# A change to a kernel

A Trainium2 kernel in raw Bass. Each change is traced through the code before it is run; then its result is given, and at the end why.

## The inputs

From the reference program:

~~~python
D_MODEL = 1024
BATCH = 1
SEQ = 256
DEPTH = 1
HEAD_DIM = 64
D_MIX = D_MODEL
MOBA_HEADS = (D_MIX // 2) // HEAD_DIM
NSA_HEADS = (D_MIX // 2) // HEAD_DIM
NSA_KV_GROUPS = 2
MOBA_BLOCK = 256
MOBA_TOPK = 3
MOBA_QCHUNK = 32
NSA_CMP_LEN = 32
NSA_CMP_STRIDE = 16
NSA_CMP_HIDDEN = 256
NSA_SLC_BLOCK = 64
NSA_SLC_TOPN = 16
NSA_WINDOW = 512
NSA_QCHUNK = 64
NSA_N_GATES = 3
REL_BUCKETS = 32
REL_MAX_EXACT = REL_BUCKETS // 2
REL_MAX_DIST = 128
N_BIAS_HEADS = MOBA_HEADS + NSA_HEADS
D_FF = 2816
RMS_EPS = 1e-6
PROJ_SIZES = (MOBA_HEADS * HEAD_DIM,) * 3 + (NSA_HEADS * HEAD_DIM,) + (NSA_KV_GROUPS * HEAD_DIM,) * 6 + (NSA_HEADS * NSA_N_GATES,)
D_IN_PROJ = sum(PROJ_SIZES)
PROJ_SPLITS = tuple(int(s) for s in np.cumsum(PROJ_SIZES)[:-1])
DEPTH_2 = 2
CHUNK = 64
N_MEM = 256
MIX_WIDTH = (D_MODEL * 3) // 4
N_MIX_HEADS = MIX_WIDTH // HEAD_DIM
MEM_WIDTH = D_MODEL - MIX_WIDTH
N_MEM_HEADS = MEM_WIDTH // HEAD_DIM
DECAY_LORA = 64
AAA_LORA = 64
GATE_LORA = 128
def setup_inputs(seed=0):
    out = dict(first_inputs(seed))
    for name, value in second_inputs(seed + 1).items():
        if name != "x":
            out[name + "_2"] = value
    return out
def setup_inputs(seed=0):
    import zlib
    import numpy as np
    out = dict(_drawn_inputs(seed))
    spreads = {}
    factors = {'norm_mix': 2.929,
     'cmp_pos_k': 4.331,
     'norm_ffn2': 2.804,
     'rwkv_w_up_2': 8.0,
     'rwkv_k_k_2': 4.895,
     'rwkv_k_a_2': 2.915,
     'rwkv_lnx_g_2': 8.0,
     'rwkv_lnx_b_2': 8.0}
    for name, (base, spread) in spreads.items():
        noise = np.random.default_rng([zlib.crc32(name.encode()), seed]).standard_normal(out[name].shape)
        drawn = base * np.exp(spread * noise) if base else spread * noise
        out[name] = __import__('jax').numpy.asarray(drawn.astype(out[name].dtype))
    for name, factor in factors.items():
        out[name] = (out[name] * factor).astype(out[name].dtype)
    return out
~~~

## The kernel

This version passes the check below. Parts that the changes do not touch are left out, as marked.

~~~python
import math
from contextlib import ExitStack
import numpy as np
import concourse.bass as bass
from concourse import mybir
F32 = mybir.dt.float32
F32R = mybir.dt.float32r
ALU = mybir.AluOpType
ACT = mybir.ActivationFunctionType
AX = mybir.AxisListType
NT = 256
DM = 1024
NF = 22
NRAW, NHI, NLO = 3, 4, 3
UW = 2048
BIG = 1e30
ALPHA = 4.0 ** 0.25
DECAY = math.exp(-0.5)
C_ID, C_KEEP, C_CEN, C_BLK = 0, 128, 256, 384
C_MLT, C_MLE, C_LEV, C_SCAN, C_I64, C_STK, C_END = 514, 578, 642, 1026, 1282, 1346, 1376
C_SEL = C_END
C_SPREAD = C_SEL + 192
C_TRI = C_SPREAD + 768
C_ONES = C_TRI + 128
C_ALL = C_ONES + 128
V_MU, V_W0, V_A0, V_KK, V_KA, V_RK, V_PK, V_PV, V_LG, V_LB, V_END = 0, 20, 26, 32, 38, 44, 50, 66, 82, 88, 94
def unit_kinds():
    ffn = [True] * 33
    mixer1 = [True] * 6 + [False, True] * 4 + [True] * 6
    rwkv = [True] * 11 + [True] * 4
    sb = [True] * 10 + [True] * 4
    return ffn + mixer1 + ffn + [True] * 2 + ffn + rwkv + ffn + ffn + sb + ffn
KINDS = unit_kinds()
NU = len(KINDS)
SPLIT_NO = [sum(KINDS[:u]) for u in range(NU)]
# ... lines 36 to 42 stand in the diff
        if t == "f1" and j == 0:
            order += [("g", 2), ("g", 3), ("d", 0)]
        else:
            order += [("g", 2 * j + 2), ("d", j), ("g", 2 * j + 3)]
    return order + [("g", NF - 2), ("g", NF - 1), ("d", NF // 2 - 2), ("d", NF // 2 - 1)]
class Rehearsal:
    real = False
    def same(self, *args, **kw):
        return self
    matmul = transpose = activation = tensor_tensor = tensor_scalar = scalar_tensor_tensor = same
    tensor_copy = tensor_reduce = tensor_tensor_reduce = tensor_tensor_scan = reciprocal = same
    memset = dma_start = then_inc = preload_act_table_set = same
class Signal:
    def __init__(self, sem):
        self.sem, self.n, self.count = sem, 0, {}
    def inc(self, *event, by=1):
        self.n += by
        assert self.count.setdefault(event, self.n) == self.n, event
        return self.sem, by
    def after(self, *event):
        return self, event
class Stream:
    def __init__(self, engine, real):
        self.e, self.real, self.passed, self.hi, self.lo = engine, real, {}, 0, 0
    def wait_ge(self, signal, event):
        if not self.real:
            return
        value = signal.count[event]
        if self.passed.get(id(signal), 0) < value:
            self.passed[id(signal)] = value
            self.e.wait_ge(signal.sem, value)
class Space:
    pass
def ar(k, at, n, shape=None, **sizes):
    v = k.AR[:, at:at + n]
    return v if shape is None else v.rearrange(shape, **sizes)
def tiles_and_signals(nc, ctx, k):
    def sb(name, shape, dt=F32):
        return ctx.enter_context(nc.sbuf_tensor(name, shape, dt))
    k.signals = []
    def sig(name):
        k.signals.append(Signal(ctx.enter_context(nc.semaphore("s_" + name))))
        return k.signals[-1]
    k.raw = [sb(f"raw{i}", [128, UW]) for i in range(NRAW)]
    k.whi = [sb(f"whi{i}", [128, UW], F32R) for i in range(NHI)]
    k.wlo = [sb(f"wlo{i}", [128, UW], F32R) for i in range(NLO)]
    k.x = sb("x", [128, 2, DM])
    k.xt = sb("xt", [128, 8, 2, 2, 128], F32R)
    k.hhi = sb("hh", [128, 3, NT], F32R)
    k.hlo = sb("hl", [128, 3, NT], F32R)
    k.gb = sb("gb", [128, 2, DM])
    k.cs = sb("cs", [128, C_END])
    k.vc = sb("vc", [128, V_END])
    k.tri = sb("tri", [128, 256], F32R)
    k.sm = sb("sm", [128, 256])
    k.AR = sb("AR", [128, 20992])
    k.P = [ctx.enter_context(nc.psum_tensor(f"P{i}", [128, 512], F32)) for i in range(8)]
    k.XC = ar(k, 16896, 2048, "p (a n) -> p a n", a=2)
    k.dist = nc.dram_tensor("by_distance", (16, 128, 512), F32).ap()
    k.s_raw = [sig(f"raw{i}") for i in range(NRAW)]
    k.s_x = [sig("x0"), sig("x1")]
    k.s_gn = [sig("gn0"), sig("gn1")]
    k.s_col = [sig("col0"), sig("col1")]
    k.s_part = [[sig(f"part{u}{s}") for s in range(2)] for u in range(2)]
    k.s_id, k.s_vec, k.s_cst, k.s_base, k.s_rel = (
        sig(n) for n in ("id", "vec", "cst", "base", "rel"))
    k.s_dist, k.s_bias, k.s_hank, k.s_w2, k.s_mem = (sig(n) for n in ("dist", "bias", "hank", "w2", "mem"))
    k.s_dup = [sig(f"dup{i}") for i in range(8)]
    k.s_gup, k.s_lora, k.s_sel, k.s_tri, k.s_out = (sig(n) for n in ("gup", "lora", "sel", "tri", "out"))
    k.s_tb, k.s_tt = sig("tb"), sig("tt")
    k.s_hi, k.s_lo, k.s_used = sig("hi"), sig("lo"), sig("used")
    k.s_tr, k.s_xh, k.s_xl = sig("tr"), sig("xh"), sig("xl")
    k.s_sl, k.s_hf, k.s_hh, k.s_hl, k.s_dn = (sig(n) for n in ("sl", "hf", "hh", "hl", "dn"))
    k.s_gh = sig("gh")
    k.s_sq, k.s_var, k.s_rt, k.s_xn = (sig(n) for n in ("sq", "var", "rt", "xn"))
    k.s_res, k.s_mean, k.s_al = sig("res"), sig("mean"), sig("al")
    k.s_ea, k.s_ev = sig("ea"), sig("ev")
    k.s_pe, k.s_po = sig("pe"), sig("po")
    k.s_dv, k.s_ac = sig("dv"), sig("ac")
    k.s_as, k.s_am, k.s_ax, k.s_at, k.s_cv, k.s_cc, k.s_ap = (
        sig(n) for n in ("as", "am", "ax", "at", "cv", "cc", "ap"))
    k.s_an = sig("an")
    k.s_c0, k.s_c1 = sig("c0"), sig("c1")
    k.s_z, k.s_na, k.s_ln, k.s_lk, k.s_zz, k.s_ze, k.s_zx, k.s_zp = (
# ... lines 127 to 163 stand in the diff
    return k.whi[n % NHI], k.wlo[n % NLO]
def mm(pe, o, l, r, start=True, stop=True):
    return pe.e.matmul(o, l, r, start=start, stop=stop, skip_group_check=True)
def mm3(pe, o, ah, al, bh, bl, start, stop):
    mm(pe, o, ah, bh, start, False)
    mm(pe, o, ah, bl, False, False)
    return mm(pe, o, al, bh, False, stop)
def tr(k, pe, o, i):
    return pe.e.transpose(o, i, k.cs[:, C_ID:C_ID + 128])
QUARTERS = ((0, 0), (0, 1), (1, 0), (1, 1))
def turn_tensor(k, pe, t, src, need, quarters=QUARTERS, banks=(4, 5, 6, 7)):
    pe.wait_ge(*k.s_id.after())
    for n, (a, g) in enumerate(quarters):
        for w in need(a, g):
            pe.wait_ge(*w)
        for j in range(4):
            last = tr(k, pe, k.P[banks[n]][:, j * 128:(j + 1) * 128], src(a, 4 * g + j))
        last.then_inc(*k.s_tr.inc(t, a, g))
def turned(k, b, a, g):
    return (k.P[b][:, :].rearrange("p (k n) -> p k n", k=4), k.xt[:, 4 * g:4 * g + 4, a, 0, :],
            k.xt[:, 4 * g:4 * g + 4, a, 1, :])
def turn_scalar(k, act, t, used, quarters=QUARTERS, banks=(4, 5, 6, 7)):
    if used is not None:
        act.wait_ge(*k.s_used.after(used))
    for n, (a, g) in enumerate(quarters):
        pv, oh, _ = turned(k, banks[n], a, g)
        act.wait_ge(*k.s_tr.after(t, a, g))
        act.e.activation(oh, pv, ACT.Copy).then_inc(*k.s_xh.inc(t, a, g))
def turn_vector(k, dve, t, quarters=QUARTERS, banks=(4, 5, 6, 7)):
    for n, (a, g) in enumerate(quarters):
        pv, oh, ol = turned(k, banks[n], a, g)
        dve.wait_ge(*k.s_xh.after(t, a, g))
        dve.e.tensor_tensor(ol, pv, oh.bitcast(F32), ALU.subtract).then_inc(*k.s_xl.inc(t, a, g))
def wait_turned(k, pe, t, g=None):
    for a in range(2):
        for h in range(2) if g is None else (g,):
            pe.wait_ge(*k.s_xl.after(t, a, h))
def tiles(t):
    return lambda a, j: t[:, a, j * 128:(j + 1) * 128]
def halves(signal, t):
    return lambda a, g: [signal.after(t, a, g)]
FIRST, SECOND = ((0, 0), (0, 1)), ((1, 0), (1, 1))
class Rms:
    def __init__(self, k, t, scale, sums, gain, free=None):
# ... lines 208 to 275 left out
def norm_vector(k, dve, norm, turn=True, low=-1):
# ... lines 277 to 280 left out
    lo_to(k, dve, low)
# ... lines 282 to 288 left out
def norm_scalar(k, act, norm, first, between, middle, then):
    norm.scalar(act, 0)
    hi_to(k, act, first)
    turn_scalar(k, act, norm.t, None, FIRST, (4, 5))
    hi_to(k, act, between)
    norm.scalar(act, 1)
    hi_to(k, act, middle)
    turn_scalar(k, act, norm.t, None, SECOND, (6, 7))
    hi_to(k, act, then)
# ... lines 298 to 302 left out
def first_tensor(k, pe, t, u, n, parts=LEAD_PARTS):
    wh, _ = weights(k, u)
    pe.wait_ge(*k.s_hi.after(u))
# ... lines 306 to 335 left out
def lead_scalar(k, act, t, u, n, cross, scale=1.0):
    act.wait_ge(*k.s_used.after(u))
    for s in range(2):
        _, low = lead_parts(k, n, s)
        act.e.activation(cross[:, s, :].rearrange("p (a t) -> p a t", a=2), low, ACT.Copy,
# ... lines 341 to 367 left out
def load_gains(k, q, name, rows):
    for j, r in enumerate(rows):
        src = bass.AP(k.gains.tensor, r * DM, [[0, 128], [1, DM]])
        q.e.dma_start(gains_tile(k, name)[:, j, :], src).then_inc(*k.s_gn[j].inc(name, by=16))
# ... lines 372 to 394 left out
def gate_bank(t, f, s):
# ... lines 396 to 398 left out
    old = q - len(banks)
    if old >= 0:
        return b, (t, 3 + old // 2, old % 2)
# ... lines 402 to 415 left out
def wide_scalar(k, act, event, b, cross, scale=1.0):
    act.e.activation(cross.rearrange("p (a t) -> p a t", a=2), wide_parts(k, b)[1], ACT.Copy,
# ... lines 418 to 442 left out
def ffn_tensor(k, pe, t, U, lead=None, filler=None, between=None):
# ... lines 444 to 487 left out
def ffn_scalar(k, act, t, U, filler=None):
    for n, (kind, f) in enumerate(ORDER[t]):
        u = U + n
        if n < len(ORDER[t]) - 1:
            hi_to(k, act, u + (2 if t == "f1" and n < 3 else 3))
        if kind == "g":
# ... lines 494 to 510 left out
            act.e.activation(hh, k.HF[:, f % 2, :].rearrange("p (a t) -> p a t", a=2), ACT.Copy).then_inc(*k.s_hh.inc(t, f))
# ... lines 512 to 516 left out
def ffn_vector(k, dve, t, U, filler=None):
    for n, (kind, f) in enumerate(ORDER[t]):
        u = U + n
        if n < len(ORDER[t]) - 1:
            lo_to(k, dve, u + 2)
# ... lines 522 to 554 left out
    per = 8 // n_units
# ... lines 556 to 561 left out
def out_tensor(k, pe, u, n, first, part, of=(0, 1), hs=(0, 1)):
# ... lines 563 to 587 left out
class Attention:
# ... lines 589 to 613 left out
    def sums_tensor(self, pe, i, need):
# ... lines 615 to 620 left out
        for a in range(2):
            for j, (o, s) in enumerate(parts[a]):
                last = mm(pe, k.P[h.get("sums", self.OB)[a]][:, c:c + 64], self.Pt[r][:, o:o + 128], h["v"](s), j == 0,
# ... lines 624 to 660 left out
    def scalar(self, act, i):
# ... lines 662 to 674 left out
        if 1 <= i <= self.n and (i - 1) % 3 == 0:
# ... lines 676 to 680 left out
            act.e.activation(self.Pt[r][:, 0:w], k.P[self.rp[j % len(self.rp)]][:, 0:w],
                             ACT.Copy).then_inc(*k.s_cc.inc(name, j))
# ... lines 683 to 792 left out
def pair_copy_scalar(k, act, i):
# ... lines 794 to 796 left out
    act.e.activation(k.PT[0], k.P[4][:, 0:384], ACT.Copy).then_inc(*k.s_c0.inc("mixer", i))
# ... lines 798 to 814 left out
def pairs_high_scalar(k, act, lot):
    b, j = PAIR_LOTS[lot]
    act.e.activation(k.xt[:, j:j + 2, :, 0, :], pairs_to_tiles(k, b), ACT.Copy).then_inc(*k.s_xh.inc("mixer", lot))
# ... lines 818 to 830 left out
def bias_scalar(k, act, j):
    if j == 8:
        act.wait_ge(*k.s_hank.after(1))
        for a in range(2):
            c = 159 - 128 * a
            act.e.activation(k.CB[:, :, a, :], k.HANK[:, :, c:c + 225:16], ACT.Copy).then_inc(*k.s_ea.inc("cb", a))
def bias_pool(k, pool):
    pool.wait_ge(*k.s_ev.after("dist"))
    for i in range(16):
        pool.wait_ge(*k.s_used.after(U_FFN1 + 3 + i))
        pool.e.dma_start(k.dist[:, 8 * i:8 * i + 8, :], k.VALS.unsqueeze(1).to_broadcast([16, 8, 512])).then_inc(
            *k.s_dist.inc(i, by=16))
    n, m = 511, 128 * 512
    pool.wait_ge(*k.s_dist.after(15))
    for i in range(4):
        pool.wait_ge(*k.s_used.after(U_FFN1 + 19 + i))
        pool.e.dma_start(k.BIAS[:, 4 * i:4 * i + 4, :],
                         bass.AP(k.dist.tensor, 4 * i * m + 127, [[n, 128], [m, 4], [1, 256]])).then_inc(*k.s_bias.inc(i, by=16))
    for i in range(2):
        pool.wait_ge(*k.s_used.after(U_FFN1 + 23 + i))
        pool.e.dma_start(k.HANK[:, 4 * i:4 * i + 4, :],
                         bass.AP(k.dist.tensor, (8 + 4 * i) * m + 127, [[n, 128], [m, 4], [1, 384]])).then_inc(*k.s_hank.inc(i, by=16))
CL_BANK, CL_COL = (5, 2), (0, 384)
CT_STEPS = (3, 4, 5, 6)
def compress_tensor(k, pe, s, half):
    u = U_MIX + 6 + 2 * (2 * s + half)
    w = k.raw[u % NRAW]
    pe.wait_ge(*k.s_raw[u % NRAW].after(u))
# ... lines 859 to 949 left out
def cmp_scalar(k, act, step):
# ... lines 951 to 953 left out
    if step in CT_STEPS:
        q = CT_STEPS.index(step)
        act.wait_ge(*k.s_pe.after("ct", q))
        act.e.activation(k.CT[0:15, q * 512:(q + 1) * 512], k.P[5][0:15, :], ACT.Copy).then_inc(*k.s_ea.inc("ct", q))
# ... lines 958 to 968 left out
    U, at = U_MIX, (i, half)
# ... lines 970 to 1007 left out
    U = U_MIX
# ... lines 1009 to 1057 left out
def mixer_scalar(k, act):
    U, P = U_MIX, k.P
    def head_cols_out(u, b, t, scale, n):
        act.wait_ge(*k.s_used.after(u))
        act.e.activation(t, to_tiles(k, b), ACT.Copy, scale=scale).then_inc(*k.s_ea.inc("qk", n))
    for n in range(3):
        lead_scalar(k, act, "mx", U + n, n, k.mx_cross[n], 0.125 if n == 2 else 1.0)
        hi_to(k, act, U + 3 + n)
# ... lines 1066 to 1069 left out
    hi_to(k, act, U + 7)
    for i in range(13):
# ... lines 1072 to 1100 left out
        if i == 8:
            for a in range(2):
                act.wait_ge(*k.s_used.after(U + 15))
                act.e.activation(k.VA[:, a, :], P[a][:, :], ACT.Copy).then_inc(*k.s_ea.inc("va", a))
# ... lines 1105 to 1107 left out
        hi_to(k, act, U + {1: 11, 2: 13, 3: 14, 4: 15, 6: 16, 7: 17, 8: 18, 10: 19}.get(i, 0))
    act.wait_ge(*k.s_ap.after("mixer", 11))
    pairs_high_scalar(k, act, "moba 1")
    hi_to(k, act, U + 21)
# ... lines 1112 to 1123 left out
def mixer_vector(k, dve):
    U, P = U_MIX, k.P
    lo_to(k, dve, U + 2)
    for n, out in enumerate((k.KV, k.KSW, k.QB[:, 0:2, :])):
        lead_vector(k, dve, "mx", n, k.mx_cross[n], out, 0.125 if n == 2 else 1.0)
        lo_to(k, dve, U + 3 + n)
# ... lines 1130 to 1134 left out
    for i in range(13):
        if i < 12:
            pair_maxima_vector(k, dve, i)
        if i == 0:
            lo_to(k, dve, U + 7)
# ... lines 1140 to 1164 left out
        lo_to(k, dve, U + {1: 9, 2: 11, 3: 13, 4: 14, 5: 15, 7: 16, 8: 17, 11: 18}.get(i, 0))
    pairs_low_vector(k, dve, "moba 1")
    lo_to(k, dve, U + 20)
def mixer_pool(k, pool):
    pool.wait_ge(*k.s_ea.after("cb", 1))
    pool.e.dma_start(k.W2, k.w2[:, :]).then_inc(*k.s_w2.inc(by=16))
    pool.wait_ge(*k.s_tt.after("mx", 0, 1))
    for s in range(2):
        pool.e.dma_start(k.X2[64:128, s, 0, 0:255], k.KV[0:64, s, 1:256]).then_inc(*k.s_dup[4 + 2 * s].inc(by=16))
        pool.e.dma_start(k.X2[0:64, s, 1, :], k.KV[64:128, s, :]).then_inc(*k.s_dup[5 + 2 * s].inc(by=16))
# ... lines 1175 to 1177 left out
    for i, (dst, s) in enumerate(((k.KS2, 0), (k.KW2, 1))):
        pool.wait_ge(*k.s_tt.after("mx", 1, s))
        pool.e.dma_start(dst[64:128, 0, :], k.KSW[0:64, s, :]).then_inc(*k.s_dup[2 * i].inc(by=16))
        pool.e.dma_start(dst[0:64, 1, :], k.KSW[64:128, s, :]).then_inc(*k.s_dup[2 * i + 1].inc(by=16))
# ... lines 1182 to 1211 left out
def mem_scalar(k, act, norm):
    turn_scalar(k, act, "mem", None, QUARTERS[0:3], (4, 5, 6))
    norm.scalar(act, 0)
    hi_to(k, act, U_FFN3)
    turn_scalar(k, act, "mem", U_FFN2 + 32, QUARTERS[3:4], (7,))
    norm.scalar(act, 1)
    hi_to(k, act, U_FFN3 + 1)
    for a in range(2):
        act.wait_ge(*k.s_used.after(U_MEM))
        act.e.activation(k.MV[:, a, :], k.P[a][:, 0:256], ACT.Copy).then_inc(*k.s_ea.inc("mv", a))
# ... lines 1222 to 1224 left out
    act.e.activation(k.MK, k.P[2][:, :].rearrange("p (j m) -> p j m", j=2), ACT.Copy).then_inc(*k.s_ea.inc("mk"))
    hi_to(k, act, U_FFN3 + 2)
    turn_scalar(k, act, norm.t, None, SECOND, (6, 7))
    hi_to(k, act, U_FFN3 + 3)
def mem_vector(k, dve, norm):
# ... lines 1230 to 1233 left out
    lo_to(k, dve, U_MEM + 1)
# ... lines 1235 to 1238 left out
    lo_to(k, dve, U_FFN3)
    turn_vector(k, dve, norm.t, FIRST, (4, 5))
    lo_to(k, dve, U_FFN3 + 1)
# ... lines 1242 to 1265 left out
def rwkv_tiles(k):
    k.S = S = [ar(k, 1536 * i, 1536) for i in range(13)]
# ... lines 1268 to 1279 left out
    k.recall, k.rpr = mem_heads(k, k.MQ), k.raw[U_BORROWED % NRAW][:, 1536:2048]
# ... lines 1281 to 1288 left out
    k.BB = pairs(k.raw[U_BORROWED % NRAW][:, 0:1536])
# ... lines 1290 to 1302 left out
def shifted_scalar(k, act, n):
# ... lines 1304 to 1308 left out
    else:
        act.wait_ge(*k.s_used.after(U_RWKV + n))
    act.wait_ge(*k.s_po.after("om"))
    for s in range(2):
        z = first + s
        act.e.activation(dst[:, z - base, :], projected(k, n, s), ACT.Copy,
# ... lines 1315 to 1327 left out
def rwkv_inputs_tensor(k, pe):
    U, P = U_RWKV, k.P
# ... lines 1330 to 1397 left out
def rwkv_inputs_scalar(k, act):
    U = U_RWKV
# ... lines 1400 to 1403 left out
    for n in range(3):
        lead_scalar(k, act, "rw", U + n, n, k.rw_cross[n])
        hi_to(k, act, U + n + 3)
# ... lines 1407 to 1409 left out
    hi_to(k, act, U + 6)
    shifted_scalar(k, act, 3)
    hi_to(k, act, U + 7)
# ... lines 1413 to 1417 left out
    for n in range(3):
        shifted_scalar(k, act, 4 + n)
        low_rank_scalar(k, act, n)
        if n < 2:
            hi_to(k, act, U + 8 + n)
    act.wait_ge(*k.s_ea.after("dg"))
    act.wait_ge(*k.s_pe.after("low", 2))
    act.e.activation(k.DGK, k.LT[:, 1, :], ACT.Copy).then_inc(*k.s_ea.inc("dgk"))
    for j in range(3):
        decayed_scalar(k, act, j)
    for n in range(3):
        shifted_scalar(k, act, 7 + n)
        hi_to(k, act, U + 10 + n)
        decayed_scalar(k, act, 3 + n)
    act.wait_ge(*k.s_used.after(U + 10))
    act.e.activation(k.MQ, to_tiles(k, QUERY_BANK), ACT.Copy, scale=0.125).then_inc(*k.s_ea.inc("mq"))
def keys_vector(k, dve, j):
    rk = k.vc[:, V_RK + j:V_RK + j + 1]
    dve.wait_ge(*k.s_cst.after())
    dve.wait_ge(*k.s_ea.after("ld", j))
    dve.e.tensor_tensor_scan(k.Cc[:, j, :], k.cs[:, C_SCAN:C_SCAN + NT], k.LD[:, j, :], 0.0, ALU.mult,
                             ALU.add).then_inc(*k.s_ev.inc("scan", j))
    dve.wait_ge(*k.s_ea.after("scaled", j))
    dve.e.tensor_tensor(k.K[:, j, :], k.K[:, j, :], k.TP[:, j, :], ALU.mult).then_inc(*k.s_ev.inc("k", j))
    dve.wait_ge(*k.s_ev.after("k", j))
    dve.wait_ge(*k.s_ev.after("z", j))
    dve.e.scalar_tensor_tensor(out=k.SQ[:, j, :], in0=k.R[:, j, :], scalar=rk, in1=k.K[:, j, :], op0=ALU.mult,
                               op1=ALU.mult).then_inc(*k.s_ev.inc("rk", j))
def decayed_vector(k, dve, j):
    dve.wait_ge(*k.s_ea.after("tp", j))
    dve.wait_ge(*k.s_po.after("b", j))
    dve.e.tensor_tensor(k.A[:, j, :], k.A[:, j, :], k.TP[:, j, :], ALU.mult).then_inc(*k.s_ev.inc("bd", j))
    dve.wait_ge(*k.s_ea.after("decay", j))
    dve.e.tensor_tensor(k.KR[:, j, :, 1, :], by_chunk(k.R[:, j, :]), by_chunk(k.Cc[:, j, :]),
                        ALU.mult).then_inc(*k.s_ev.inc("rd", j))
def rwkv_inputs_vector(k, dve):
    U = U_RWKV
    lo_to(k, dve, U + 2)
    for n in range(3):
        lead_vector(k, dve, "rw", n, k.rw_cross[n], k.rw_cross[n])
        shifted_vector(k, dve, n)
        lo_to(k, dve, U + n + 3)
    shifted_vector(k, dve, 3)
    dve.wait_ge(*k.s_pe.after("norms"))
    dve.e.tensor_scalar(k.NRM[0], k.P[5][0:96, 0:NT], 1e-24, None, ALU.max).then_inc(*k.s_ev.inc("root in"))
    dve.wait_ge(*k.s_ea.after("root"))
    dve.e.reciprocal(k.NRM[0], k.NRM[1]).then_inc(*k.s_dv.inc("root"))
    for n in range(3):
        lo_to(k, dve, U + 6 + n)
        shifted_vector(k, dve, 4 + n)
        if n == 0:
            for m in range(3):
                dve.wait_ge(*k.s_pe.after("spread", m))
                for i in range(2):
                    j = 2 * m + i
                    dve.e.scalar_tensor_tensor(out=k.KK[:, j, :], in0=k.K[:, j, :], scalar=k.vc[:, V_KK + j:V_KK + j + 1],
                                               in1=k.P[1 + m][:, i * NT:(i + 1) * NT], op0=ALU.mult,
                                               op1=ALU.mult).then_inc(*k.s_ev.inc("kk", j))
        keys_vector(k, dve, 2 * n)
        keys_vector(k, dve, 2 * n + 1)
    lo_to(k, dve, U + 9)
    for j in range(3):
# ... lines 1480 to 1486 stand in the diff
def rwkv_inputs_pool(k, pool):
    for h in range(2):
        for a in range(2):
            pool.wait_ge(*k.s_xn.after("rw", a, h))
    pool.e.dma_start(k.GUP, k.gup[:, :]).then_inc(*k.s_gup.inc(by=16))
    pool.e.dma_start(k.LORA, k.lora[:, :]).then_inc(*k.s_lora.inc(by=16))
    pool.wait_ge(*k.s_vec.after())
    pool.e.tensor_scalar(k.OM, k.vc[:, V_MU:V_MU + 20], -1.0, 1.0, ALU.mult, ALU.add).then_inc(*k.s_po.inc("om"))
    pool.e.tensor_scalar(k.OKA, k.vc[:, V_KA:V_KA + 6], -1.0, 1.0, ALU.mult, ALU.add).then_inc(*k.s_po.inc("oka"))
    pool.e.dma_start(k.S[11][:, 0:960], k.cst[:, C_SEL:C_TRI]).then_inc(*k.s_sel.inc(by=16))
    scale_pool(k, pool, "f4", 1.0, "rw", k.s_used.after(U_RWKV + 2))
    def before(j):
        pool.wait_ge(*k.s_ea.after("scaled", j))
        pool.e.tensor_tensor(k.A[:, j, :], k.A[:, j, :], k.KK[:, j, :], ALU.mult).then_inc(*k.s_po.inc("b", j))
        pool.wait_ge(*k.s_ev.after("scan", j))
        pool.e.tensor_tensor(k.LD[:, j, :], k.Cc[:, j, :], k.LD[:, j, :], ALU.subtract).then_inc(*k.s_po.inc("before", j))
    def decayed(j):
        pool.wait_ge(*k.s_ea.after("tp", j))
        pool.wait_ge(*k.s_ev.after("rk", j))
        pool.e.tensor_tensor(k.K[:, j, :], k.K[:, j, :], k.TP[:, j, :], ALU.mult).then_inc(*k.s_po.inc("kd", j))
        pool.wait_ge(*k.s_ea.after("before", j))
        pool.e.tensor_tensor(k.KR[:, j, :, 0, :], by_chunk(k.KK[:, j, :]), by_chunk(k.LD[:, j, :]),
                             ALU.mult).then_inc(*k.s_po.inc("kkd", j))
        pool.e.tensor_copy(k.WL[:, 4 * j:4 * j + 4], k.Cc[:, j, 63:NT:64]).then_inc(*k.s_po.inc("wl", j))
    for j in range(6):
        before(j)
    for j in range(6):
        decayed(j)
TOKEN_PARTS = ((0, 4), (4, 2))
def by_tokens_tensor(k, pe, name, src, need, banks, after, through=None):
    for w in need:
        pe.wait_ge(*w)
    for n in range(4):
        a, (lo, w) = n // 2, TOKEN_PARTS[n % 2]
        for x in after[n]:
            pe.wait_ge(*x)
        for j in range(w):
            o, i = k.P[banks[n]][:, j * 128:(j + 1) * 128], src[:, lo + j, a * 128:(a + 1) * 128]
            last = tr(k, pe, o, i) if through is None else mm(pe, o, i, through)
        last.then_inc(*k.s_pe.inc("turn", name, n))
def by_tokens_scalar(k, act, name, dst, banks):
    for n in (0, 2):
        act.wait_ge(*k.s_pe.after("turn", name, n))
        act.e.activation(dst[:, n // 2, 0:512], k.P[banks[n]][:, :], ACT.Copy).then_inc(*k.s_ea.inc("turn", name, n))
# ... lines 1531 to 1544 left out
def bonus_vector(k, dve, n):
    dve.wait_ge(*k.s_pe.after("bonus", n))
    dve.wait_ge(*k.s_lo.after(U_BORROWED))
# ... lines 1548 to 1555 left out
        last = mm(pe, k.P[GATE_BANKS[n]][:, i * NT:(i + 1) * NT], k.GUP[:, (2 * n + i) * 128:(2 * n + i) * 128 + 128], k.DGK)
    last.then_inc(*k.s_pe.inc("gates", n))
def rwkv_products_tensor(k, pe):
    P = k.P
    by_tokens_tensor(k, pe, "v", k.VT, [k.s_ev.after("z", 17)], V_BANKS,
                     [[], [k.s_ev.after("bonus", 0)], [], []], k.cs[:, C_CEN:C_CEN + 128])
    for j in range(6):
        pe.wait_ge(*k.s_ev.after("rd", j))
        pe.wait_ge(*k.s_po.after("kd", j))
        pe.wait_ge(*k.s_po.after("kkd", j))
    for m in range(6):
        src, banks = (k.A, k.K)[m // 3], PRODUCT_BANKS[m % 3]
        if m == 0:
            pe.wait_ge(*k.s_ea.after("mq"))
        if m == 1:
            pe.wait_ge(*k.s_ev.after("bonus", 2))
        if m == 2:
            for n in (0, 2):
                pe.wait_ge(*k.s_ea.after("turn", "v", n))
        if m >= 3:
            pe.wait_ge(*k.s_ev.after("product", m - 3))
        for i in range(4):
            q, j = divmod(4 * (m % 3) + i, 6)
            for hb, p in QUADRANTS:
                c, o = 2 * q + p, 64 * hb
                d = P[banks[hb]][64 * p:64 * p + 64, i * 128:(i + 1) * 128].rearrange("p (s t) -> p s t", s=2)
                last = mm(pe, d, src[o:o + 64, j, c * 64:(c + 1) * 64], k.KR[o:o + 64, j, c, :, :])
        last.then_inc(*k.s_pe.inc("product", m))
        if m == 2:
            pe.wait_ge(*k.s_ev.after("turn", "v", 3))
            gates_tensor(k, pe, 0)
            pe.wait_ge(*k.s_ev.after("turn", "v", 1))
            gates_tensor(k, pe, 1)
        if m == 3:
            pe.wait_ge(*k.s_ea.after("gates", 0))
            gates_tensor(k, pe, 2)
    by_tokens_tensor(k, pe, "k", k.K, [], K_BANKS, [[k.s_ea.after("gates", 2)], [k.s_ea.after("gates", 1)],
                                                    [k.s_ev.after("product", 3)], []])
    by_tokens_tensor(k, pe, "b", k.A, [], B_BANKS, [[k.s_ev.after("product", 4)], [], [k.s_ev.after("product", 5)], []])
def rwkv_products_scalar(k, act):
    by_tokens_scalar(k, act, "v", k.Vt, V_BANKS)
    for n, after in ((0, 1), (2, 2), (1, 2)):
        act.wait_ge(*k.s_pe.after("gates", after))
        act.e.activation(k.GT2[:, 2 * n:2 * n + 2, :], to_tiles(k, GATE_BANKS[n]), ACT.Copy).then_inc(*k.s_ea.inc("gates", n))
# ... lines 1600 to 1606 stand in the diff
    for j in range(6):
        dve.wait_ge(*k.s_po.after("wl", j))
    m0 = k.cs[:, C_MLT:C_MLT + 64].unsqueeze(1).to_broadcast([128, 4, 64])
    m1 = k.cs[:, C_MLE:C_MLE + 64].unsqueeze(1).to_broadcast([128, 4, 64])
    for m in range(6):
        d0, d1 = ((k.AT, k.RBT), (k.CTm, k.RKT))[m // 3]
        parts = [(slice(8 * (m % 3) + hb, 8 * (m % 3) + 8, 2),
                  k.P[PRODUCT_BANKS[m % 3][hb]][:, :].rearrange("p (h s t) -> p h s t", h=4, s=2)) for hb in range(2)]
        dve.wait_ge(*k.s_pe.after("product", m))
        for at, pv in parts:
            last = dve.e.tensor_tensor(d0[:, at, :], pv[:, :, 0, :], m0, ALU.mult)
        last.then_inc(*k.s_ev.inc("strict", m))
        for at, pv in parts:
            last = dve.e.tensor_tensor(d1[:, at, :], pv[:, :, 1, :], m1, ALU.mult)
        last.then_inc(*k.s_ev.inc("product", m))
    by_tokens_vector(k, dve, "k", k.Kt, K_BANKS)
    by_tokens_vector(k, dve, "b", k.Bt, B_BANKS)
RECALL_BANKS = 6, 7
def recall_scores_tensor(k, pe, h):
    q, key, P = k.recall[h]["q"], k.recall[h]["k"], k.P[RECALL_BANKS[0]]
    pe.wait_ge(*(k.s_ax.after("recall", h - 1) if h else k.s_ea.after("cv", 2)))
    pe.wait_ge(*k.s_ea.after("mq"))
    for a in range(2):
        last = mm(pe, P[:, a * 256:(a + 1) * 256], q[:, a * 128:(a + 1) * 128], key)
    last.then_inc(*k.s_as.inc("recall", h))
def recall_turn_tensor(k, pe, h):
    if h:
        pe.wait_ge(*k.s_ev.after("memo", h - 1))
    pe.wait_ge(*k.s_ax.after("recall", h))
    for j in range(0, 512, 128):
        last = tr(k, pe, k.P[RECALL_BANKS[1]][:, j:j + 128], k.rpr[:, j:j + 128])
    last.then_inc(*k.s_at.inc("recall", h))
def recall_sums_tensor(k, pe, h):
    pe.wait_ge(*k.s_cc.after("recall", h))
    for a in range(2):
        for s in range(2):
            o = a * 256 + s * 128
            last = mm(pe, k.P[RECALL_BANKS[1]][:, a * 64:(a + 1) * 64], k.rpr[:, o:o + 128], k.recall[h]["v"](s), s == 0, s == 1)
    last.then_inc(*k.s_ap.inc("recall", h))
def recall_maxima_vector(k, dve, h):
    m = k.MX[:, 4 * h:4 * h + 4]
    dve.wait_ge(*k.s_as.after("recall", h))
    dve.e.tensor_reduce(m[:, 0:2], k.P[RECALL_BANKS[0]][:, :].rearrange("p (a n) -> p a n", a=2), AX.X,
                        ALU.max).then_inc(*k.s_dv.inc("recall", "max", h))
# ... lines 1651 to 1660 left out
def recall_copy_scalar(k, act, h):
    act.wait_ge(*k.s_at.after("recall", h))
    act.e.activation(k.rpr, k.P[RECALL_BANKS[1]][:, :], ACT.Copy).then_inc(*k.s_cc.inc("recall", h))
# ... lines 1664 to 1682 left out
def memo_scalar(k, act):
    act.wait_ge(*k.s_tr.after("memo"))
    act.e.activation(k.xt[:, 6:8, :, 0, :], memo_turned(k), ACT.Copy).then_inc(*k.s_xh.inc("memo"))
# ... lines 1686 to 1713 left out
def values_scalar(k, act, g):
    act.wait_ge(*k.s_pe.after("cv", g))
    act.e.activation(k.CV[:, GROUPS[g], :], eight(VALUE_BANKS[g], k), ACT.Copy, scale=-1.0).then_inc(*k.s_ea.inc("cv", g))
# ... lines 1717 to 1722 left out
def reading_keys_scalar(k, act, g):
    act.wait_ge(*k.s_pe.after("kk", g))
    act.e.activation(k.S[5][:, 512 * g:512 * g + 512], k.P[KEY_BANKS[g]][:, :], ACT.Copy).then_inc(*k.s_ea.inc("kk", g))
# ... lines 1726 to 1862 left out
def rwkv_inverse_scalar(k, act):
    def first(l, s):
        if l < 5:
            for p in range(2):
                act.wait_ge(*k.s_pe.after("t", l, s))
                act.e.activation(part(k.T1, s, p), six(k, INV_BANKS[s][p]), ACT.Copy).then_inc(*k.s_ea.inc("t", l, s, p))
# ... lines 1869 to 1874 left out
    for s in range(2):
        act.wait_ge(*k.s_pe.after("x", 0, s))
        for e in range(2):
            act.e.activation(alternate(k.X, s, e), six(k, INV_BANKS[s][e]), ACT.Copy).then_inc(*k.s_ea.inc("x", 0, s, e))
# ... lines 1879 to 1952 left out
            o, j = 64 * (h % 2), h // 2
            last = mm(pe, parity(k, READ_BANKS[c // 2], 64 * (c % 2))(h), k.KR[o:o + 64, j, c, 1, :], k.STT[c][o:o + 64, j, :],
                      False, True)
        return last
    pe.wait_ge(*k.s_ea.after("kk", 2))
    values_to_states((0, 1))
    for g in range(3):
        for s in range(2):
            for e in range(2):
                if s <= (8 * g + 7) // 12:
                    pe.wait_ge(*inverse_x(k, 5, s, e))
        by_inverse(U_BANKS[g], g, lambda i, o: k.CV[o:o + 64, i, :]).then_inc(*k.s_pe.inc("u0", g))
    for g in range(3):
        if g == 1:
            pe.wait_ge(*k.s_xl.after("memo"))
        by_inverse(G_BANKS[g], g, lambda i, o: head_cols(k.KKt[o:o + 64, i // 12, :], i % 12)).then_inc(*k.s_pe.inc("g", g))
    pe.wait_ge(*k.s_ea.after("u0", 1))
    updates_to_states((0, 1)).then_inc(*k.s_pe.inc("z", 0))
    pe.wait_ge(*k.s_ea.after("u0", 2))
    values_to_states((2,))
    updates_to_states((2,))
    for g in range(3):
        pe.wait_ge(*k.s_ev.after("g", g))
    state_product(k, pe, M_BANKS, (1, 2), lambda c, h: block(k.G, c, h), lambda c, h: head_cols(of_chunk(k.Bt, c), h),
                  True, True).then_inc(*k.s_pe.inc("m"))
    state_product(k, pe, H_BANKS, (1, 2), lambda c, h: block(k.G, c, h), lambda c, h: block(k.RBT, c, h),
                  True, True).then_inc(*k.s_pe.inc("h", 1))
    state_product(k, pe, H_BANKS, (3,), lambda c, h: block(k.G, c, h), lambda c, h: block(k.RBT, c, h),
                  True, True).then_inc(*k.s_pe.inc("h", 3))
    next_state(1)
    for c in (1, 2):
        pe.wait_ge(*k.s_ev.after("h", c))
    read_own(0)
    next_state(2)
    read_state(1).then_inc(*k.s_pe.inc("read", 0))
    read_own(1)
    read_state(2)
    read_state(3).then_inc(*k.s_pe.inc("read", 1))
def out_memo_tensor(k, pe):
    pe.wait_ge(*k.s_xl.after("memo"))
    pe.wait_ge(*k.s_ev.after("state", 2))
    out_both_tensor(k, pe, U_RWKV + 11, 3, True)
def rwkv_chunks_scalar(k, act):
    load_root(k, act)
# ... lines 1997 to 2002 stand in the diff
            act.e.activation(k.SQR[:, a, 384 * i:384 * i + 384], k.P[READ_BANKS[a][i]][:, 0:384],
                             ACT.Square).then_inc(*k.s_ea.inc("squares", a, i))
    def root(a):
        var = k.VAR[:, 12 * a:12 * a + 12]
        act.wait_ge(*k.s_ev.after("var", a))
        act.e.activation(var, var, ACT.Sqrt).then_inc(*k.s_ea.inc("root", a))
    def high(a):
        for g, (lo, w) in enumerate(TOKEN_PARTS):
            act.wait_ge(*k.s_ev.after("heads", a, g))
            act.e.activation(k.xt[:, lo:lo + w, a, 0, :], k.Y[:, a, lo:lo + w, :], ACT.Copy).then_inc(*k.s_xh.inc("rwo", a, g))
    squares(0)
    root(0)
    squares(1)
    high(0)
    root(1)
    high(1)
def rwkv_chunks_vector(k, dve):
    i64 = k.cs[:, C_I64:C_I64 + 64].unsqueeze(1).to_broadcast([128, 6, 64])
    def state(c):
# ... lines 2022 to 2027 stand in the diff
    state(0)
    for c in (1, 2):
        dve.wait_ge(*k.s_pe.after("m"))
        dve.e.tensor_tensor(k.KR[:, :, c, 0, :], i64, six(k, M_BANKS[c]), ALU.subtract).then_inc(*k.s_ev.inc("m", c))
    for c in (1, 2, 3):
        dve.wait_ge(*k.s_pe.after("h", max(1, c // 3 * 3)))
        dve.e.tensor_tensor(k.KR[:, :, c, 1, :], k.KR[:, :, c, 1, :], six(k, H_BANKS[c]),
                            ALU.subtract).then_inc(*k.s_ev.inc("h", c))
    state(1)
    state(2)
    for a in range(2):
        group_norm_vector(k, dve, a)
        lo_to(k, dve, U_RWKV + 13 + a)
        heads_vector(k, dve, a)
def group_norm_vector(k, dve, a):
    var, sq = k.VAR[:, 12 * a:12 * a + 12], k.SQR[:, a, :].rearrange("p (h d) -> p h d", h=12)
    for i in range(2):
        dve.wait_ge(*k.s_ea.after("squares", a, i))
    dve.e.tensor_reduce(var, sq, AX.X, ALU.add).then_inc(*k.s_dv.inc("squares", a))
    dve.wait_ge(*k.s_dv.after("squares", a))
    dve.e.tensor_scalar(var, var, 1.0 / 64, 64e-5, ALU.mult, ALU.add).then_inc(*k.s_ev.inc("var", a))
    dve.wait_ge(*k.s_ea.after("root", a))
    dve.e.reciprocal(var, var).then_inc(*k.s_dv.inc("normed", a))
    dve.wait_ge(*k.s_dv.after("normed", a))
    for i in range(2):
        cf = var[:, 6 * i:6 * i + 6].unsqueeze(2).to_broadcast([128, 6, 64])
        dve.e.tensor_tensor(of_parity(k.OUT[:, a, :], i), six(k, READ_BANKS[a][i]), cf, ALU.mult).then_inc(*k.s_ev.inc("normed", a, i))
def heads_tensor(k, pe, a):
    for i in range(2):
        pe.wait_ge(*k.s_ev.after("normed", a, i))
    for g, (lo, w) in enumerate(TOKEN_PARTS):
        for j in range(w):
            last = tr(k, pe, k.P[READ_BANKS[a][g]][:, j * 128:(j + 1) * 128], k.OUT[:, a, (lo + j) * 128:(lo + j) * 128 + 128])
        last.then_inc(*k.s_tr.inc("rwo", a, g))
def heads_vector(k, dve, a):
    for j in range(6):
        dve.wait_ge(*k.s_po.after("gates", j))
    for g, (lo, w) in enumerate(TOKEN_PARTS):
        pv = k.P[READ_BANKS[a][g]][:, 0:128 * w].rearrange("p (j t) -> p j t", j=w)
        y, at = k.Y[:, a, lo:lo + w, :], slice(128 * a, 128 * a + 128)
        dve.wait_ge(*k.s_tr.after("rwo", a, g))
        dve.e.tensor_tensor(y, pv, k.GT2[:, lo:lo + w, at], ALU.mult).then_inc(*k.s_dv.inc("gated", a, g))
        dve.wait_ge(*k.s_dv.after("gated", a, g))
        dve.e.tensor_tensor(y, y, k.BB[:, lo:lo + w, at], ALU.add).then_inc(*k.s_ev.inc("heads", a, g))
# ... lines 2072 to 2075 left out
def rwkv_out_tensor(k, pe, lead):
    units = [(U_RWKV + 12 + n, n) for n in range(3)]
# ... lines 2078 to 2098 left out
    S = k.S
# ... lines 2100 to 2108 left out
def masks_pool(k, pool):
# ... lines 2110 to 2116 left out
    pool.e.dma_start(k.TRIRAW, k.cst[:, C_TRI:C_ALL]).then_inc(*k.s_tri.inc(by=16))
# ... lines 2118 to 2208 left out
def stick_high_scalar(k, act, g):
    act.wait_ge(*k.s_used.after(U_SB + 9))
    act.wait_ge(*k.s_zp.after(2 * g + 1))
    act.e.activation(k.xt[:, 2 * g:2 * g + 2, :, 0, :], sums_to_tiles(k, g), ACT.Copy).then_inc(*k.s_xh.inc("sbh", g))
# ... lines 2213 to 2225 left out
def sb_memo_scalar(k, act):
    act.wait_ge(*k.s_used.after(U_SB + 9))
    act.wait_ge(*k.s_tr.after("sbmemo"))
    act.e.activation(k.xt[:, 6:8, :, 0, :], sb_memo_turned(k), ACT.Copy).then_inc(*k.s_xh.inc("sbmemo"))
# ... lines 2230 to 2263 left out
    U = U_SB
# ... lines 2265 to 2299 left out
    def out(u, n, part, of=(0, 1)):
# ... lines 2301 to 2328 left out
def stick_mixer_scalar(k, act):
    U, P, att = U_SB, k.P, k.recall2
    act.e.preload_act_table_set("natural_log_exp_and_others")
    def head_cols_out(u, b, t, scale, name, n):
        act.wait_ge(*k.s_used.after(u))
        act.e.activation(t[:, 2 * n:2 * n + 2, :], to_tiles(k, b), ACT.Copy, scale=scale).then_inc(*k.s_ea.inc(name, n))
    for n in range(3):
        lead_scalar(k, act, "sb", U + n, n, k.cross[n], 0.125 if n < 2 else 1.0)
        if n != 1:
            hi_to(k, act, U + 4 + n)
    att.scalar(act, 0)
    z_scalar(k, act, 0)
    for i in range(1, 4):
        att.scalar(act, i)
        if i == 2:
            hi_to(k, act, U + 7)
    for a in range(2):
        act.wait_ge(*k.s_used.after(U + 4))
        act.e.activation(k.VS[:, a, 0:512], P[a][:, :], ACT.Copy).then_inc(*k.s_ea.inc("vs", 0, a))
# ... lines 2348 to 2350 left out
    hi_to(k, act, U + 8)
    head_cols_out(U + 5, 0, k.Q, 0.125, "qs", 1)
    z_scalar(k, act, 1)
    hi_to(k, act, U + 9)
# ... lines 2355 to 2357 left out
    hi_to(k, act, U + 10)
# ... lines 2359 to 2362 left out
    hi_to(k, act, U + 11)
    act.wait_ge(*k.s_used.after(U + 9))
    act.e.activation(k.VS[:, :, 512:768], to_tiles(k, 0), ACT.Copy).then_inc(*k.s_ea.inc("vs", 1))
# ... lines 2366 to 2370 left out
    hi_to(k, act, U + 12)
    z_scalar(k, act, 5)
    stick_scalar(k, act, 4)
    hi_to(k, act, U + 13)
    stick_scalar(k, act, 5)
    hi_to(k, act, U + 14)
    stick_high_scalar(k, act, 2)
    hi_to(k, act, U + 15)
    load_root(k, act)
def stick_mixer_vector(k, dve):
    U, att = U_SB, k.recall2
    lo_to(k, dve, U + 2)
    for n, out in enumerate((k.MQ, k.Q[:, 0:2, :], k.K2[:, 0:2, :])):
        lead_vector(k, dve, "sb", n, k.cross[n], out, 0.125 if n < 2 else 1.0)
        lo_to(k, dve, U + 3 + n)
# ... lines 2386 to 2390 left out
    lo_to(k, dve, U + 6)
# ... lines 2392 to 2395 left out
    lo_to(k, dve, U + 7)
    log_vector(k, dve, 1)
    split_vector(k, dve, 1)
    lo_to(k, dve, U + 8)
# ... lines 2400 to 2402 left out
    lo_to(k, dve, U + 9)
# ... lines 2404 to 2406 left out
    lo_to(k, dve, U + 10)
# ... lines 2408 to 2410 left out
    lo_to(k, dve, U + 11)
# ... lines 2412 to 2414 left out
    lo_to(k, dve, U + 12)
# ... lines 2416 to 2418 left out
    lo_to(k, dve, U + 13)
    stick_vector(k, dve, 5)
    stick_low_vector(k, dve, 2)
    lo_to(k, dve, U + 14)
def sync_program(k, sp):
    def tokens(a):
        sp.e.dma_start(k.x[:, a, :], k.x_in[a * 128:(a + 1) * 128, :]).then_inc(*k.s_x[a].inc(by=16))
    def part(u, s):
        w = slice(1024 * s, 1024 * s + 1024)
        sp.e.dma_start(k.raw[u][:, w], k.ws[u, :, w]).then_inc(*k.s_part[u][s].inc(by=16))
    sp.e.dma_start(k.XCOL[:, 0:1032], k.x_col[:, 0:1032]).then_inc(*k.s_col[0].inc(by=16))
    sp.e.dma_start(k.XCOL[:, 1032:2056], k.x_col[:, 1032:2056]).then_inc(*k.s_col[1].inc(by=16))
# ... lines 2431 to 2436 left out
    load_units(k, sp, 2, NRAW)
    def gains(name, rows_, after):
        for w in after:
            sp.wait_ge(*w)
        load_gains(k, sp, name, rows_)
    def normed(t):
        return [k.s_xn.after(t, a, h) for a in range(2) for h in range(2)]
    load_units(k, sp, NRAW, 6)
    sp.e.dma_start(k.vc[:, :], k.vec[:, :]).then_inc(*k.s_vec.inc(by=16))
    sp.e.dma_start(k.cs[:, C_KEEP:C_END], k.cst[:, C_KEEP:C_END]).then_inc(*k.s_cst.inc(by=16))
    gains("mx", (0,), [])
    load_units(k, sp, 6, U_MIX + 6)
    load_units(k, sp, U_MIX + 6, U_MIX + 10)
    gains("f2", (1,), normed("mx"))
    load_units(k, sp, U_MIX + 10, U_FFN2 + 6)
    gains("f3", (2,), normed("f2"))
    load_units(k, sp, U_FFN2 + 6, U_FFN3 + 6)
    gains("rw", (3, 4), normed("f3"))
    load_units(k, sp, U_FFN3 + 6, U_RWKV + 15)
    gains("f4", (5, 6), [k.s_pe.after("read", 1)])
    load_units(k, sp, U_RWKV + 16, U_RWKV + 17)
    load_units(k, sp, U_RWKV + 15, U_RWKV + 16)
    load_units(k, sp, U_RWKV + 17, U_FFN4 + 6)
    gains("f5", (7, 8), normed("f4"))
    load_units(k, sp, U_FFN4 + 6, U_FFN5 + 6)
    gains("sb", (9, 10), normed("f5"))
    load_units(k, sp, U_FFN5 + 6, U_FFN6 + 1)
    gains("f6", (11, 12), [k.s_tr.after("sbmemo")])
    load_units(k, sp, U_FFN6 + 1, U_FFN6 + 6)
    gains("end", (13, 14), normed("f6"))
    load_units(k, sp, U_FFN6 + 6, NU)
    for a in range(2):
        for h in range(2):
            sp.wait_ge(*k.s_xn.after("end", a, h))
        sp.e.dma_start(k.out[a * 128:(a + 1) * 128, :], k.x[:, a, :]).then_inc(*k.s_out.inc(a, by=16))
    sp.wait_ge(*k.s_out.after(1))
def pool_program(k, pool):
    pool.e.memset(k.ONE, 1.0).then_inc(*k.s_po.inc("one"))
    pool.e.dma_start(k.cs[:, 0:C_KEEP], k.cst[:, 0:C_KEEP]).then_inc(*k.s_id.inc(by=16))
    pool.e.dma_start(k.BASE, k.base[:, :]).then_inc(*k.s_base.inc(by=16))
    pool.e.dma_start(k.RELX, k.relx[:, :]).then_inc(*k.s_rel.inc(by=16))
# ... lines 2478 to 2480 left out
    pool.e.dma_start(k.MEM, k.mem_in.rearrange("(a p) n -> p a n", p=128)).then_inc(*k.s_mem.inc(by=16))
# ... lines 2482 to 2493 left out
def norms(k):
    k.norm = {
# ... lines 2496 to 2499 left out
        "f4": LayerNorm(k, "f4", 1.0, rows_done(k, "rw", U_RWKV + 14), "f4"),
# ... lines 2501 to 2505 left out
def begin_high_tensor(k, pe, u, s):
    wh, _ = weights(k, u)
    for c in range(8):
        pe.wait_ge(*k.s_xl.after("f1", c))
        if u == 2:
            pe.wait_ge(*k.s_hi.after(u))
        else:
            pe.wait_ge(*k.s_hi.after("part", u, s, 1 if u else c // 4))
# ... lines 2514 to 2543 left out
def begin_scalar(k, act):
    act.wait_ge(*k.s_dv.after("one"))
    act.e.activation(k.sm[:, 31:32], k.sm[:, 30:31], ACT.Sqrt)
    def high(c):
        act.wait_ge(*k.s_col[c // 4].after())
        act.wait_ge(*k.s_col[0].after())
        act.e.activation(k.xt[:, c, :, 0, :], k.XRAW[:, c, :, :], ACT.Copy,
                         scale=k.GCOL[:, c:c + 1]).then_inc(*k.s_xh.inc("f1", c))
    def part(u, s, lo, hi):
        w = slice(1024 * s + 512 * lo, 1024 * s + 512 * hi)
        act.wait_ge(*k.s_part[u][s].after())
        act.e.activation(k.whi[u][:, w], k.raw[u][:, w], ACT.Copy).then_inc(*k.s_hi.inc("part", u, s, hi - 1))
# ... lines 2556 to 2575 left out
    hi_to(k, act, U_FFN1 + 2)
    act.wait_ge(*k.s_pe.after("rrow"))
    act.e.activation(k.RROW, k.P[7][:, 0:256], ACT.Copy).then_inc(*k.s_ea.inc("rrow"))
def begin_vector(k, dve):
    dve.e.memset(k.sm[:, 30:31], 1.0).then_inc(*k.s_dv.inc("one"))
    def low(u, s):
        w = slice(1024 * s, 1024 * s + 1024)
        dve.wait_ge(*k.s_hi.after("part", u, s, 1))
        dve.e.tensor_tensor(k.wlo[u][:, w], k.raw[u][:, w], k.whi[u][:, w].bitcast(F32),
# ... lines 2585 to 2607 left out
    lo_to(k, dve, U_FFN1 + 2)
def first_units(U):
    return [U, U + 1, U + 2]
def tensor_program(k, pe):
# ... lines 2612 to 2623 left out
    lead_tensor(k, pe, "rw", tiles(k.x), first_units(U_RWKV))
# ... lines 2625 to 2637 left out
def scalar_program(k, act):
# ... lines 2639 to 2646 left out
    norm_scalar(k, act, k.norm["rw"], U_RWKV + 2, U_RWKV + 2, U_RWKV + 2, U_RWKV + 3)
# ... lines 2648 to 2690 left out
def build(nc, ws, cst, vec, base, relx, gains, x_in, x_col, mem_in, lora, gup, w2, out):
    k = Space()
    k.ws, k.cst, k.vec, k.base, k.relx, k.gains, k.x_in, k.x_col, k.mem_in = ws, cst, vec, base, relx, gains, x_in, x_col, mem_in
# ... lines 2694 to 2742 left out
def lay_out(i):
# ... lines 2744 to 2757 left out
    def square(w, order=range(4)):
# ... lines 2759 to 2803 left out
    ws = np.stack(units)
# ... lines 2805 to 2822 left out
    return {
        "ws": ws, "cst": cst, "vec": vec, "base": base, "relx": relx, "gains": gains, "x_in": i["x"][0],
# ... lines 2825 to 2838 left out
~~~

## The check

Each version is built for the chip and then run in the instruction-level simulator with its race detector on. The run must end, and the outputs must be finite and agree with the reference within bounds. A version can fail by a data race, a semaphore race, a deadlock, NaN or inf, wrong values, a read of memory that it has not written, or a refusal by the build. The simulator fills memory that was never written with NaN and refuses most reads of bytes that still belong to an earlier tile.

## Change 1, to the kernel above

~~~diff
--- before.py
+++ after.py
@@ -36,7 +36,11 @@
 SPLIT = [u for u in range(NU) if KINDS[u]]
 U_FFN1, U_MIX, U_FFN2, U_MEM, U_FFN3, U_RWKV, U_FFN4, U_FFN5, U_SB, U_FFN6 = (
     int(v) for v in np.cumsum([0, 33, 20, 33, 2, 33, 15, 33, 33, 14]))
-U_BORROWED = U_RWKV + 12
+U_BORROWED = U_RWKV + 11
+def raw_slot(u):
+    return (2 * U_RWKV + 29 - u if u in (U_RWKV + 14, U_RWKV + 15) else u) % NRAW
+def raw_before(u):
+    return {U_RWKV + 14: U_RWKV + 12, U_RWKV + 15: U_BORROWED}.get(u, u - NRAW)
 def ffn_order(t=None):
     order = [("g", 0), ("g", 1)]
     for j in range(NF // 2 - 2):
@@ -127,37 +131,37 @@
         sig(n) for n in ("z", "na", "ln", "lk", "zz", "ze", "zx", "zp"))
 def load_units(k, sp, first, last):
     for u in range(first, last):
-        old = u - NRAW
+        old = raw_before(u)
         if old >= 0:
             if KINDS[old]:
                 sp.wait_ge(*k.s_lo.after(old))
             else:
                 sp.wait_ge(*k.s_used.after(old))
-        if u == U_BORROWED + NRAW:
+        if old == U_BORROWED:
             sp.wait_ge(*k.s_ev.after("heads", 1, 1))
-        s = k.s_raw[u % NRAW]
-        sp.e.dma_start(k.raw[u % NRAW][:, :], k.ws[u, :, :]).then_inc(*s.inc(u, by=16))
+        s = k.s_raw[raw_slot(u)]
+        sp.e.dma_start(k.raw[raw_slot(u)][:, :], k.ws[u, :, :]).then_inc(*s.inc(u, by=16))
 def hi_to(k, act, last):
     while act.hi <= min(last, NU - 1):
         u = act.hi
         act.hi += 1
         if KINDS[u]:
             n = SPLIT_NO[u]
-            act.wait_ge(*k.s_raw[u % NRAW].after(u))
+            act.wait_ge(*k.s_raw[raw_slot(u)].after(u))
             if n >= NHI:
                 act.wait_ge(*k.s_used.after(SPLIT[n - NHI]))
-            act.e.activation(k.whi[n % NHI][:, :], k.raw[u % NRAW][:, :], ACT.Copy).then_inc(*k.s_hi.inc(u))
+            act.e.activation(k.whi[n % NHI][:, :], k.raw[raw_slot(u)][:, :], ACT.Copy).then_inc(*k.s_hi.inc(u))
 def lo_to(k, dve, last):
     while dve.lo <= min(last, NU - 1):
         u = dve.lo
         dve.lo += 1
         if KINDS[u]:
             n = SPLIT_NO[u]
-            dve.wait_ge(*k.s_raw[u % NRAW].after(u))
+            dve.wait_ge(*k.s_raw[raw_slot(u)].after(u))
             if n >= NLO:
                 dve.wait_ge(*k.s_used.after(SPLIT[n - NLO]))
             dve.wait_ge(*k.s_hi.after(u))
-            dve.e.tensor_tensor(k.wlo[n % NLO][:, :], k.raw[u % NRAW][:, :], k.whi[n % NHI][:, :].bitcast(F32),
+            dve.e.tensor_tensor(k.wlo[n % NLO][:, :], k.raw[raw_slot(u)][:, :], k.whi[n % NHI][:, :].bitcast(F32),
                                 ALU.subtract).then_inc(*k.s_lo.inc(u))
 def weights(k, u):
     n = SPLIT_NO[u]
@@ -1480,7 +1484,8 @@
         decayed_vector(k, dve, j)
     for n in range(3):
         shifted_vector(k, dve, 7 + n)
-        lo_to(k, dve, U + 10 + n)
+        if n < 2:
+            lo_to(k, dve, U + 10 + n)
         decayed_vector(k, dve, 3 + n)
     for n in range(3):
         bonus_vector(k, dve, n)
@@ -1600,7 +1605,7 @@
     act.wait_ge(*k.s_pe.after("product", 5))
     by_tokens_scalar(k, act, "k", k.Kt, K_BANKS)
     by_tokens_scalar(k, act, "b", k.Bt, B_BANKS)
-    hi_to(k, act, U_RWKV + 14)
+    hi_to(k, act, U_RWKV + 13)
 def rwkv_products_vector(k, dve):
     by_tokens_vector(k, dve, "v", k.Vt, V_BANKS)
     dve.wait_ge(*k.s_ea.after("dgk"))
@@ -1997,6 +2002,7 @@
     for g in range(3):
         act.wait_ge(*k.s_pe.after("u0", g))
         act.e.activation(k.U0[:, GROUPS[g], :], eight(U_BANKS[g], k), ACT.Copy).then_inc(*k.s_ea.inc("u0", g))
+    hi_to(k, act, U_RWKV + 14)
     def squares(a):
         act.wait_ge(*k.s_pe.after("read", a))
         for i in range(2):
@@ -2022,6 +2028,7 @@
         wl = k.WLv[:, :, c].unsqueeze(2).to_broadcast([128, 6, 64])
         dve.wait_ge(*k.s_pe.after("z", c))
         dve.e.tensor_tensor(k.STT[c + 1], six(k, Z_BANKS[c]), wl, ALU.mult).then_inc(*k.s_ev.inc("state", c))
+    lo_to(k, dve, U_RWKV + 12)
     for g in range(3):
         dve.wait_ge(*k.s_pe.after("g", g))
         dve.e.tensor_copy(k.G[:, GROUPS[g], :], eight(G_BANKS[g], k)).then_inc(*k.s_ev.inc("g", g))
~~~

### Trace

1. The hunks, in the diff's order.
 - Constants: `U_BORROWED` moves from `U_RWKV + 12` to `U_RWKV + 11`. `raw_slot` and `raw_before` are new.
 - `load_units`, `hi_to`, `lo_to`: the `k.raw` and `k.s_raw` index becomes `raw_slot(u)`, the predecessor becomes `raw_before(u)`, and the heads wait is keyed on `old == U_BORROWED`.
 - `rwkv_inputs_vector`: the third `lo_to`, for `U + 12`, goes.
 - `rwkv_products_scalar`: `hi_to` stops at `U_RWKV + 13`.
 - `rwkv_chunks_scalar`: `hi_to(k, act, U_RWKV + 14)` is added after the `u0` copies.
 - `rwkv_chunks_vector`: `lo_to(k, dve, U_RWKV + 12)` is added before the `g` copies.

2. Numbers. The cumulative sum gives U_FFN1 0, U_MIX 33, U_FFN2 53, U_MEM 86, U_FFN3 88, U_RWKV 121, U_FFN4 136. `NRAW` is 3. The borrowed unit was 133 (slot 1) and is now 132 (slot 0). `raw_slot(135)` is (242 + 29 - 135) % 3 = 136 % 3 = 1, and `raw_slot(136)` is 135 % 3 = 0. All other units use u % 3:
 - 131 slot 2, 132 slot 0, 133 slot 1, 134 slot 2
 - 135 slot 1, 136 slot 0, 137 slot 2, 138 slot 0, 139 slot 1

3. Predecessors given by `raw_before`: 134 gives 131 (slot 2, agrees), 135 gives 133 (slot 1, agrees), 136 gives 132 (slot 0, agrees), and 137 gives 134 (slot 2, agrees). 138 gives 135, but 135 sat in slot 1, while slot 0 was last filled by 136. 139 gives 136, but slot 1 was last filled by 135. Units 138 and 139 are followed up in steps 7 and 8.

4. The borrowed slot. `k.BB` and `k.rpr` lie in `k.raw[U_BORROWED % NRAW]`, now raw[0]. Could `bonus_vector` write BB before unit 132 has been split? It waits `k.s_lo.after(U_BORROWED)`, which is lo(132). The input loop still reaches U + 11 = 132 at n = 1, because `if n < 2` admits n = 0 and 1. lo(132) in turn waits hi(132), so both readers of the raw data have finished. That closes. The load of 136 into raw[0] waits lo(132) and then `k.s_ev.after("heads", 1, 1)`, the last BB read on the vector engine. The parts that end the recall reads of `k.rpr` are left out in places; `out_memo_tensor` runs after `xl("memo")`, and `lo_to` for 135 waits used(132) before heads(1, 1), so those reads are ordered too if used(132) is that product's signal.

5. Does the moved split work form a cycle? lo(133) now stands before the `g` copies. lo(133) needs raw 133, hi(133) and used(130). The scalar input loop calls `hi_to(k, act, U + 10 + n)`, which reaches 133 at n = 2, so hi(133) is already issued. Unit 130 is U + 9, a projection consumed in the input phase. Unit 134 needs lo(131), from the input loop, so `hi_to(..., U_RWKV + 13)` can proceed. Unit 135's load waits lo(133), and hi(135) on the scalar queue follows the three `u0` copies. The tensor engine's "z" 0 needs only `ea("u0", 1)`, which comes before that. lo(133) frees load 135, then hi(135). No cycle appears.

6. Later splits: lo(134) at a = 0 and lo(135) at a = 1 of `lo_to(k, dve, U_RWKV + 13 + a)`. With NLO 3, lo(135) needs used(132), produced by `out_memo_tensor`, which waits state(2). The vector engine issues `state(2)` before the group-norm loop. `squares(0)` on the scalar engine follows hi(135), which step 5 releases. This part closes without a hang. All waits here use `raw_slot` consistently on both sides, so the semaphores count in the order of the loads.

7. Unit 138. After the gains, the sync queue runs `load_units(k, sp, U_RWKV + 16, U_RWKV + 17)`, which is 137 into raw[2] after lo(134). Next is `load_units(k, sp, U_RWKV + 15, U_RWKV + 16)`, which is 136 into raw[0] after lo(132) and heads(1, 1). Then `load_units(k, sp, U_RWKV + 17, U_FFN4 + 6)` starts at 138. Its only wait is `sp.wait_ge(*k.s_lo.after(old))` with old = 135, and its destination is `k.raw[raw_slot(138)]`, raw[0].
 Does lo(135) imply that load 136 has landed and been read? In `rwkv_chunks_vector`, `lo_to(k, dve, U_RWKV + 13 + a)` with a = 1 is issued before `heads_vector(k, dve, 1)`, which increments heads(1, 1). Load 136 is issued only after heads(1, 1). So lo(135) lies in the past of load 136 and says nothing about its completion. The wait is already satisfied when the queue reaches 138.
 Does being on one queue order the two transfers? The Trainium skill's DMA page states that two DMAs through the same engine are not ordered and that the completion semaphore is the only ordering an author has. Two writes of the full [128, 2048] raw[0] are then in flight with no wait between them.

8. The readers of 136 are exposed as well. `hi_to` reads raw[0] for unit 136 after `k.s_raw[0]` reaches 136's count, and lo(136) reads it later. Load 138 waits for neither. Both loads also increment `s_raw[0]` by 16, so the wait for 136's value could be filled partly by 138's increments, as the same skill page warns for two DMAs sharing one semaphore. Unit 139 goes to raw[1] after lo(136). lo(135) is earlier on the vector queue, and lo(136)'s wait on its hi does not alter that the true occupant, 135, was split before. heads(1, 1), which the sync queue has waited for, follows lo(135) with DVE waits between, so 139 is harmless. From 140 on, u - 3 names the true occupant.

9. Ranking. The earliest certain fault is load 138 overwriting raw[0] while load 136 is still writing it. The missing order is lo(136), and the wait present is for 135. It occurs on every schedule, since 138's wait is met before 136 is even issued. The shared count on `s_raw[0]` is a semaphore race from the same pair, but it needs the later wait by the scalar engine, whereas the overlapping writes conflict as soon as the second DMA is issued. Wrong weights for 136 would be the consequence beyond that. The forecast is a data race, with a semaphore race on `s_raw[0]` as the nearest alternative report.

Verdict before the run: it fails with a data race (chance of passing: 4 in 100).

### Result

The version failed with a data race.

~~~text
RaceCondition: Single-core race (core 0)
WRITE(raw0) without proper synchronization with prior op WRITE(raw0) that updates s_raw0 to 720, but this WRITE only waited on s_raw0 >= 704. Both are SDMA packets (numbered per (queue, engine) ring, over the whole run, in the order their producers registered them): prior is packets on HWDGE queue of SP (qSPDynamicHW) engines 0,1,2,3,4,5,6,7,8,9,10,11,12,13,14,15 (#152 on engine 0); current is packets on HWDGE queue of SP (qSPDynamicHW) engines 0,1,2,3,4,5,6,7,8,9,10,11,12,13,14,15 (#153 on engine 0): same ring (engine 0), but no packet from #152 up to (not including) #153 carries DMB or WB, a [cut]
Prior Instruction I-2738 :  SP DMACopy wait:S[s_ev]>=158 out=[dt.float32@raw0_set:[[2048, 128], [1, 2048]]] in=[dt.float32@ws_set+35651584:[[2048, 128], [1, 2048]]] queue=qSPDynamicHW mode=Copy oob_is_err=True cce_op=AluOpType.bypass single_packet=False ant_dge_precooked=True  update:S[s_raw0]+=16
Current Instruction I-2740 :  SP DMACopy wait:S[s_lo]>=134 out=[dt.float32@raw0_set:[[2048, 128], [1, 2048]]] in=[dt.float32@ws_set+36175872:[[2048, 128], [1, 2048]]] queue=qSPDynamicHW mode=Copy oob_is_err=True cce_op=AluOpType.bypass single_packet=False ant_dge_precooked=True  update:S[s_raw0]+=16
~~~

## Trying a fix

Step 7 found it: source offsets 35651584 and 36175872 are units 136 and 138; `s_raw0` 720 is 136's count, 704 is 132's. Slot and predecessor must agree. Keeping `raw_slot` reversed from 135 onward makes `u - NRAW` true again, without making 138 wait for `lo(136)`.

~~~diff
--- before.py
+++ after.py
@@ -39,5 +39,5 @@
 U_BORROWED = U_RWKV + 11
 def raw_slot(u):
-    return (2 * U_RWKV + 29 - u if u in (U_RWKV + 14, U_RWKV + 15) else u) % NRAW
+    return (2 * U_RWKV + 29 - u if u >= U_RWKV + 14 else u) % NRAW
 def raw_before(u):
     return {U_RWKV + 14: U_RWKV + 12, U_RWKV + 15: U_BORROWED}.get(u, u - NRAW)
~~~

Units 135 to 139 now take slots 1, 0, 2, 1, 0. Load 138 follows `lo(135)` into slot 1 and 139 follows `lo(136)` into slot 0; each later unit follows its true occupant. The waits of 138 onward match the passing kernel's, so no new cycle is expected. The remaining risk is a left-out line that indexes `k.raw` or `k.s_raw` by `u % NRAW` for a late unit. Chance of passing: 88 in 100.

The patched version passed the check.

The pass confirms that no race between these loads is left in the simulator; the patched version was not run on a chip. The patch cures the fault: load 138 now follows the split of its slot's true occupant, 135, and 139 that of 136. It adds no wait and keeps the change's early borrowing, but the exchange of two units becomes a lasting reversal of the slots. No other printed line needs mending.

## Why change 1 failed

The Trainium skill's DMA page gives the deciding rule: a later write is not ordered after an earlier one by sharing a queue, only by a wait on its completion. Before the change `u % NRAW` served every unit, so `u - NRAW` named the slot's occupant, whose awaited split or use followed its landing. A chip could be harmed: 138 could overwrite 136's weights while they land or before they are split (not run).

The trace in hindsight. Step 7 decided it, and step 3 had already found the mismatch.

Step 5 is false where it says the tensor engine's "z" 0 "needs only" `ea("u0", 1)`: the same queue first passes `ea("kk", 2)`, the `inverse_x` waits and `xl("memo")`. The patched version's pass shows no deadlock in the simulator, so the step's conclusion holds there. Step 4 rested on left-out lines for the end of the `k.rpr` reads.

The second fault, the shared count on `s_raw[0]` in step 8, was not reported. In the patched version 138 counts on `s_raw[1]` after lo(135), and 139 on `s_raw[0]` after lo(136). Each increment is thus ordered after the waits for the earlier unit's count, which makes it safe.

To carry over. When a change permutes which buffer some loads use, recompute for every later load, until the rotation is regular again, which unit last filled its slot, and check that the load is ordered, directly or through other waits, after that unit's landing and every use of the slot since. Issue on the same DMA queue does not give that order.
